# A change to a kernel

A Trainium2 kernel in Tile. Each change is traced through the code before it is run; then its result is given, and at the end why.

## The inputs

From the reference program:

~~~python
D_MODEL = 1024
BATCH = 1
SEQ = 512
DEPTH = 1
N_META = 16
CHUNK = 64
META_PAD = (-N_META) % CHUNK
DN_HEADS = 8
DN_DK = 128
DN_DV = 128
DN_QK = DN_HEADS * DN_DK
DN_VW = DN_HEADS * DN_DV
DN_CONV = 5
SC_WIDTH = 1024
SC_CONV = 3
D_FF = -(-8 * D_MODEL // (3 * 256)) * 256
RMS_EPS = 1e-6
L2_EPS = 1e-6
SPLIT_SIZES = [DN_QK, DN_QK, DN_VW, DN_VW, 2 * DN_HEADS, 2 * DN_HEADS,
               SC_WIDTH, SC_WIDTH, SC_WIDTH, D_MODEL, D_MODEL]
W_IN_COLS = sum(SPLIT_SIZES)
SPLIT_POINTS = list(np.cumsum(SPLIT_SIZES)[:-1].tolist())
DEPTH_2 = 2
EPS_RMS = 1e-6
EPS_LN = 1e-5
W_CONV = D_MODEL
CONV_K = 31
W_POOL = D_MODEL
POOL_WINDOWS = (2, 4, 8, 16)
POOL_GROUPS = len(POOL_WINDOWS)
POOL_GW = W_POOL // POOL_GROUPS
W_EVEN_IN = 3 * W_CONV + 2 * W_POOL
W_EVEN_MIX = W_CONV + W_POOL
LRU_HEADS = 12
LRU_HD = 128
W_LRU = LRU_HEADS * LRU_HD
LRU_CONV_K = 4
LRU_C = 8.0
N_EVEN = (DEPTH_2 + 1) // 2
N_ODD = DEPTH_2 // 2
_drawn_inputs = setup_inputs
def setup_inputs(seed=0):
    out = dict(first_inputs(seed))
    for name, value in second_inputs(seed + 1).items():
        if name != "x":
            out[name + "_2"] = value
    return out
def setup_inputs(seed=0):
    import zlib
    import numpy as np
    out = dict(_drawn_inputs(seed))
    spreads = {}
    factors = {'dn_norm_w': 7.421,
     'norm2_w': 3.879,
     'norm_even_2': 4.611,
     'conv_a_b_2': 8.0,
     'ln_a_g_2': 8.0,
     'ln_a_b_2': 33.067,
     'pool_b_2': 8.0,
     'norm_odd_2': 6.127,
     'b_rg_2': 64.0,
     'b_ig_2': 47.006,
     'final_norm_2': 7.984,
     'conv_c_b_2': 8.0}
    for name, (base, spread) in spreads.items():
        noise = np.random.default_rng([zlib.crc32(name.encode()), seed]).standard_normal(out[name].shape)
        drawn = base * np.exp(spread * noise) if base else spread * noise
        out[name] = __import__('jax').numpy.asarray(drawn.astype(out[name].dtype))
    for name, factor in factors.items():
        out[name] = (out[name] * factor).astype(out[name].dtype)
    return out
~~~

## The kernel

This version passes the check below. Parts that the changes do not touch are left out, as marked.

~~~python
from contextlib import ExitStack
import concourse.bass as bass
import concourse.tile as tile
from concourse import mybir
from concourse._compat import with_exitstack
F32 = mybir.dt.float32
F32R = mybir.dt.float32r
AF = mybir.ActivationFunctionType
ALU = mybir.AluOpType
ADD, SUB, MUL, MIN, MAX = ALU.add, ALU.subtract, ALU.mult, ALU.min, ALU.max
NT = 512
NM = 16
T = NT + NM
D = 1024
KD = 8
DFF = 2816
NFF = DFF // 128
NH = 8
LRU = 12
BIG = 1.0e30
NEG = -1.0e4
WIN = {"q": 0, "k": 8, "v": 16, "z": 24, "sb": 32, "sc": 40, "sx": 48, "ga": 56, "gb": 64, "ba": 72}
PCOLS = {}
# ... lines 24 to 32 left out
NPAR = _off
CCOLS = {}
_off = 0
for _n, _w in [("id", 128), ("tu", 128), ("tl", 128), ("one", 128), ("mf", 128), ("mb", 128),
               ("mm", 32), ("hm", 2), ("sel", 16), ("qs", 2), ("pfix", 4 * 16), ("zz", 1)]:
    CCOLS[_n] = _off
    _off += _w
NCON = _off
NSLOT = 67
PW = dict(norm=4, bc=6, tr=4, mask=4, lt=6, piv=0.9, asm=8, l32=5, l64=5, ms=4, chunk=9, fin=6)
HIP = 100
LAG = 3
POOL_CONV = (0, 3)
CONV = ((0, (0, 3)), (13, (1, 4, 6)), (24, (2, 5, 7)))
TAP, FILL = 1.5, 207
@with_exitstack
def tile_kernel(ctx, tc, x_in, par_in, con_in, w_in, w_dn, w_sc, w_out, w_gu, w_down,
                w_ine, w_pool, w_ok, w_oa, w_ob, w_ino, w_ri, w_ok2, w_om2, out, dbg=None):
    nc = tc.nc
    V, S, G, PE = nc.vector, nc.scalar, nc.gpsimd, nc.tensor
    dbg = dbg or {}
    cp = ctx.enter_context(tc.tile_pool(name="cp", bufs=1))
    wp = ctx.enter_context(tc.tile_pool(name="wp", bufs=3))
    gp = ctx.enter_context(tc.tile_pool(name="gp", bufs=1))
    dr = ctx.enter_context(tc.tile_pool(name="dr", bufs=1, space=bass.MemoryType.DRAM))
    pm = ctx.enter_context(tc.tile_pool(name="pm", bufs=4, space=bass.MemoryType.PSUM))
    par = cp.tile([128, NPAR], F32, name="par")
    con = cp.tile([128, NCON], F32, name="con")
    nc.scalar.dma_start(par, par_in)
    nc.scalar.dma_start(con, con_in)
    def pcol(n, i=0, w=1):
        o = PCOLS[n] + i
        return par[:, o:o + w]
    def cons(n, w, o=0):
        o += CCOLS[n]
        return con[:, o:o + w]
# ... lines 69 to 72 left out
    eps = cp.tile([128, 4], F32, name="eps")
# ... lines 74 to 77 left out
    def dump(name, ap):
        if name in dbg:
            nc.gpsimd.dma_start(dbg[name], ap)
    def hi():
        return tc.high_priority(offset=HIP)
    def slot(nm, n=NT, dt=F32):
        return gp.tile([128, T], dt, tag="g", name=nm, bufs=NSLOT)[:, :n]
    def slot3(nm, a, b, dt=F32):
        return slot(nm, a * b, dt).rearrange("p (a b) -> p a b", a=a)
    def small(nm, n):
        return gp.tile([128, 256], F32, tag="sm", name=nm, bufs=8)[:, :n]
    def small3(nm, a, b):
        return small(nm, a * b).rearrange("p (a b) -> p a b", a=a)
    def stat(nm, n=NT):
        return gp.tile([128, T], F32, tag="bc", name=nm, bufs=4)[:, :n]
    def pair(nm, n=NT):
        return slot(nm + "h", n, F32R), slot(nm + "l", n, F32R)
    def bank(nm="mm"):
        return pm.tile([128, 512], F32, tag="mm", name=nm, bufs=MMB[0])
    MMB = [4]
    last_w = [None]
    whe = [S]
    def wload(src, n, tags=("wh", "wl"), bufs=2):
        with hi():
            raw = wp.tile([128, 1024], F32, tag="wr", name="wr", bufs=4)
            last_w[0] = nc.sync.dma_start(raw[:, :n], src)
            wh = wp.tile([128, 1024], F32R, tag=tags[0], name="wh", bufs=bufs)
            wl = wp.tile([128, 1024], F32R, tag=tags[1], name="wl", bufs=bufs)
            if whe[0] is S:
                S.copy(wh[:, :n], raw[:, :n])
            else:
                V.tensor_copy(wh[:, :n], raw[:, :n])
            G.tensor_tensor(wl[:, :n], raw[:, :n], wh[:, :n].bitcast(F32), SUB)
        return wh, wl
    def mm3(ps, wt, o, xh, xl, first, last):
        wh, wl = wt
        PE.matmul(ps, wh[:, o:o + 128], xh, start=first, stop=False)
        PE.matmul(ps, wh[:, o:o + 128], xl, start=False, stop=False)
        PE.matmul(ps, wl[:, o:o + 128], xh, start=False, stop=last)
    def split(src, pr, eng=S):
        if eng is S:
            S.copy(pr[0], src)
        else:
            V.tensor_copy(pr[0], src)
        V.tensor_tensor(pr[1], src, pr[0].bitcast(F32), SUB)
    def evac(dst, p, R):
        with hi():
            V.tensor_tensor(dst, p, R, MUL)
    def dense(units, xs):
        ps = bank()
        nk = sum(k for _, k in units)
        i = 0
        for src, k in units:
            wt = wload(src, k * 128)
            for j in range(k):
                xh, xl = xs(i)
                mm3(ps, wt, j * 128, xh, xl, i == 0, i == nk - 1)
                i += 1
        return ps
    hx = [None] * KD
    def hxs(i):
        return hx[i]
    def hxx(i):
        h, l = hx[i]
        return h[:, NM:T], l[:, NM:T]
    def norm_in(k, src, gcol, n, eng=S):
        hx[k] = pair("hx", n)
        if eng is S:
            S.activation(hx[k][0], src, AF.Copy, scale=gcol)
        else:
            V.tensor_scalar(hx[k][0], src, gcol, None, MUL)
        V.scalar_tensor_tensor(hx[k][1], src, gcol, hx[k][0].bitcast(F32), MUL, SUB)
    lc = cp.tile([128, LRU], F32, name="lc")
    lt_ = cp.tile([128, LRU], F32, name="lt_")
# ... lines 152 to 157 left out
    lc2 = cp.tile([128, LRU], F32, name="lc2")
    V.tensor_scalar(lc2, lc, 2.0, None, MUL)
    yb_d = dr.tile([8, 128, NT], F32, name="yb_d")
    gr_d = dr.tile([16, NT], F32, name="gr_d")
    gm_d = dr.tile([8, NM], F32, name="gm_d")
    bm_d = dr.tile([8, NM], F32, name="bm_d")
    c1 = ExitStack()
    pd = c1.enter_context(tc.tile_pool(name="pd", bufs=4, space=bass.MemoryType.PSUM))
    def dbank(nm):
        return pd.tile([128, 512], F32, tag="dn", name=nm)
    R1 = cp.tile([128, T], F32, name="R1")
# ... lines 169 to 175 left out
    for k in range(KD):
# ... lines 177 to 180 left out
        else:
            sq = slot("sq", T)
            S.activation(sq, hr, AF.Square)
            V.tensor_tensor(acc, acc, sq, ADD)
    def proj(blk, pieces, wt=None, mk=None):
        wh, wl = wt or wload(w_in[blk], 1024)
        pss = [(mk or bank)("mm") for _ in pieces]
        for j in range(KD):
            h, l = hx[j]
            o = j * 128
            for p, (a, n) in zip(pss, pieces):
                PE.matmul(p[:, :n], wh[:, o:o + 128], h[:, a:a + n], start=(j == 0), stop=False)
                PE.matmul(p[:, :n], wh[:, o:o + 128], l[:, a:a + n], start=False, stop=False)
            for p, (a, n) in zip(pss, pieces):
                PE.matmul(p[:, :n], wl[:, o:o + 128], h[:, a:a + n], start=False, stop=(j == KD - 1))
        return [(p[:, :n], a, n) for p, (a, n) in zip(pss, pieces)]
    FULL = [(0, 264), (264, 264)]
    TAIL = [(14, 256), (270, 258)]
# ... lines 199 to 216 left out
    nega = cp.tile([128, 1], F32, name="nega")
# ... lines 218 to 231 left out
    beta = cp.tile([128, 4, 16], F32, name="beta")
    V.tensor_copy(beta[:, :, 0:8], gt[:, :, 64:72])
    V.tensor_copy(beta[:, :, 8:16], gt[:, :, 96:104])
    gc = cp.tile([128, 4, 16], F32, name="gc")
    gl = cp.tile([128, 4, 16], F32, name="gl")
# ... lines 237 to 244 left out
    eg = cp.tile([128, 4, 16], F32, name="eg")
    neg_eg = cp.tile([128, 4, 16], F32, name="neg_eg")
    bd = cp.tile([128, 4, 16], F32, name="bd")
# ... lines 248 to 262 left out
    grm = cp.tile([8, NM], F32, name="grm")
# ... lines 264 to 266 left out
    mcol = cp.tile([32, 3, 4], F32, name="mcol")
# ... lines 268 to 273 left out
    mrow = cp.tile([32, 128], F32, name="mrow")
    nc.sync.dma_start(mrow, gm_d.rearrange("(o h) t -> o (h t)", o=1).to_broadcast([32, 128]))
    mbd = cp.tile([32, 4], F32, name="mbd")
    V.tensor_tensor(mbd, mcol[:, 2, :], mcol[:, 0, :], SUB)
    S.activation(mbd, mbd, AF.Exp)
    V.tensor_tensor(mbd, mbd, mcol[:, 1, :], MUL)
    mbh = cp.tile([32, 2, 4], F32, name="mbh")
    for h in range(2):
        V.tensor_scalar(mbh[:, h, :], mbd, con[0:32, CCOLS["hm"] + h:CCOLS["hm"] + h + 1], None, MUL)
    def shifted(y, x, o, n, e, w):
        lo, hi_ = max(0, -(o + e)), min(n, x.shape[1] - o - e)
        V.scalar_tensor_tensor(y[:, lo:hi_], x[:, o + lo + e:o + hi_ + e], w, y[:, lo:hi_], MUL, ADD)
    def conv5(st, kind, j, h):
        cb = slot("cb", T)
        for p, a, n in proj(WIN[kind] + h, TAIL if kind == "q" else FULL):
            evac(cb[:, a:a + n], p, R1[:, a:a + n])
        o, n = (NM, NT) if kind == "q" else (0, T)
        y = slot("y", n)
        cw = {"q": 0, "k": 8, "v": 16}[kind] + h
        S.activation(y, cb[:, o:o + n], AF.Copy, scale=pcol("dnc", cw * 5 + 2))
        for i in (0, 1, 3, 4):
            shifted(y, cb, o, n, i - 2, pcol("dnc", cw * 5 + i))
        th = slot("th", n)
        S.activation(th, y, AF.Tanh, scale=0.5)
        V.scalar_tensor_tensor(y, th, 1.0, y, ADD, MUL)
        st[kind, j] = y
    def heads(hb, st):
        return [(5.4, lambda kind=kind, j=j: conv5(st, kind, j, 2 * hb + j)) for kind in "qkv" for j in range(2)]
    def delta(hb, st, zs):
        steps = []
        def add(w):
            def deco(f):
                steps.append((w, f))
                return f
            return deco
        nd = dr.tile([4, T], F32, name=f"nd{hb}")
        ld = dr.tile([65, 32, 32], F32, name=f"ld{hb}")
        dd = dr.tile([65, 32, 32], F32, name=f"dd{hb}")
        @add(PW["norm"])
        def _():
            pn = dbank("pn")
            pmn = dbank("pmn")
            i = 0
            for kind in "qk":
                for j in range(2):
                    s = st[kind, j]
                    n = NT if kind == "q" else T
                    sq = slot("sqq", n)
                    S.activation(sq, s, AF.Square)
                    sel = cons("sel", 4, 4 * i)
                    PE.matmul(pn[0:4, :], sel, sq[:, n - NT:n], start=(i == 0), stop=(i == 3))
                    if kind == "k":
                        PE.matmul(pmn[0:4, 0:NM], sel, sq[:, 0:NM], start=(j == 0), stop=(j == 1))
                    i += 1
            nr = slot("nr", T)[0:4]
            qs = con[0:4, CCOLS["qs"]:CCOLS["qs"] + 1]
            qb = con[0:4, CCOLS["qs"] + 1:CCOLS["qs"] + 2]
            S.activation(nr[:, NM:T], pn[0:4, :], AF.Sqrt, scale=qs, bias=qb)
            S.activation(nr[:, 0:NM], pmn[0:4, 0:NM], AF.Sqrt, scale=qs, bias=qb)
            V.reciprocal(nr, nr)
            nc.sync.dma_start(nd, nr)
        @add(PW["bc"])
        def _():
            for j in range(2):
                for i, kind in enumerate("qk"):
                    bc = stat("bc", T)
                    r = 2 * i + j
                    nc.sync.dma_start(bc, nd[r:r + 1, :].to_broadcast([128, T]))
                    if kind == "q":
                        V.tensor_tensor(st["q", j], st["q", j], bc[:, NM:T], MUL)
                    else:
                        V.tensor_tensor(st["k", j], st["k", j], bc, MUL)
        @add(PW["tr"])
        def _():
            km = small("km", 64).rearrange("p (a h t) -> p a h t", a=2, h=2)
            for j in range(2):
                G.tensor_copy(km[:, 0, j, :], st["k", j][:, 0:NM])
                G.tensor_copy(km[:, 1, j, :], st["v", j][:, 0:NM])
            st["km"] = km
            for j in range(2):
                for kind in "kv":
                    ps = dbank("trp")
                    for c in range(4):
                        PE.transpose(ps[:, c * 128:(c + 1) * 128],
                                     st[kind, j][:, NM + c * 128:NM + (c + 1) * 128], ident)
                    tk = slot3(kind + "tok", 4, 128)
                    S.copy(tk, ps.rearrange("p (c t) -> p c t", c=4))
                    st[kind + "t", j] = tk
            ps = dbank("trm")
            kmt = small3("kmt", 2, 128)[0:32]
            for i in range(2):
                PE.transpose(ps[0:32, i * 128:(i + 1) * 128], km[:, i].rearrange("p h t -> p (h t)"), ident)
            S.copy(kmt, ps[0:32, 0:256].rearrange("p (c t) -> p c t", c=2))
            st["kmt"] = kmt
        L, A, W = {}, {}, {}
        gbs = {}
        def load_g(j, d):
            gb = stat("gb")
            nc.sync.dma_start(gb, gr_d[8 * d + 2 * hb + j:8 * d + 2 * hb + j + 1, :].to_broadcast([128, NT]))
            gbs[j, d] = gb
        def products(j):
            kT, qT = st["k", j], st["q", j]
            pk = dbank("pk")
            pq = dbank("pq")
            for c in range(4):
                kc = kT[:, NM + c * 128:NM + (c + 1) * 128]
                PE.matmul(pk[:, c * 128:(c + 1) * 128], kc, kc, start=True, stop=True)
            for c in range(4):
                kc = kT[:, NM + c * 128:NM + (c + 1) * 128]
                PE.matmul(pq[:, c * 128:(c + 1) * 128], kc, qT[:, c * 128:(c + 1) * 128], start=True, stop=True)
            st["pk", j], st["pq", j] = pk, pq
        def masked(j, d):
            h = 8 * d + 2 * hb + j
            gb, pk, pq = gbs[j, d], st["pk", j], st["pq", j]
            E = slot3("E", 4, 128)
            for c in range(4):
                V.scalar_tensor_tensor(E[:, c, :], gb[:, c * 128:(c + 1) * 128], gc[:, c, h:h + 1],
                                       cons("mb" if d else "mf", 128), SUB, MIN)
            S.activation(E, E, AF.Exp)
            L[d, j] = slot3("L", 4, 128)
            for c in range(4):
                V.scalar_tensor_tensor(L[d, j][:, c, :], pk[:, c * 128:(c + 1) * 128], beta[:, c, h:h + 1],
                                       E[:, c, :], MUL, MUL)
            V.tensor_tensor(E, pq.rearrange("p (c t) -> p c t", c=4), E, MUL)
            A[d, j] = E
        for j in range(2):
            for d in range(2):
                @add(PW["mask"])
                def _(j=j, d=d):
                    load_g(j, d)
                    if d == 0:
                        products(j)
                    masked(j, d)
        @add(PW["lt"])
        def _():
            km = st["km"][:, 0].rearrange("p h t -> p (h t)")
            ps = dbank("pkm")
            PE.matmul(ps[0:32, 0:32], km, km, start=True, stop=True)
            Em = small("Em", 32)[0:32]
            Lm = small("Lm", 32)[0:32]
            V.scalar_tensor_tensor(Em, mrow[:, 32 * hb:32 * hb + 32], mcol[:, 0, hb:hb + 1],
                                   con[0:32, CCOLS["mm"]:CCOLS["mm"] + 32], SUB, MIN)
            S.activation(Em, Em, AF.Exp)
            V.scalar_tensor_tensor(Lm, ps[0:32, 0:32], mcol[:, 1, hb:hb + 1], Em, MUL, MUL)
            lt = slot3("lt", 16, 32)
            for b in range(4):
                q = slice(32 * b, 32 * b + 32)
                for j in range(2):
                    S.copy(lt[q, 4 * j:4 * j + 4], L[0, j][q, :, q])
                    V.transpose(lt[q, 8 + 4 * j:12 + 4 * j], L[1, j][q, :, q])
                nc.sync.dma_start(ld[16 * b:16 * b + 16].rearrange("n j i -> j n i"), lt[q])
            nc.sync.dma_start(ld[64:65].rearrange("n j i -> j n i"), Lm.rearrange("j (n i) -> j n i", n=1))
            lf = wp.tile([128, 1024], F32, tag="lf", name="lf", bufs=1)[0:65].rearrange("p (i c) -> p i c", i=32)
            nc.sync.dma_start(lf, ld)
            st["lf"] = lf
        def pivot(a):
            if a == 0:
                df = wp.tile([128, 1024], F32, tag="df", name="df", bufs=1)[0:65]
                V.tensor_tensor(df.rearrange("p (i c) -> p i c", i=32), st["lf"], st["lf"], SUB)
                V.memset(df[:, 0:1024:33], 1.0)
                st["df"] = df.rearrange("p (i c) -> p i c", i=32)
            lf, df = st["lf"], st["df"]
            ni = 31 - a
            tv = small3("ltmp", ni, a + 1)[0:65]
            V.tensor_tensor(tv, lf[:, a, a + 1:32].unsqueeze(2).to_broadcast([65, ni, a + 1]),
                            df[:, a:a + 1, 0:a + 1].to_broadcast([65, ni, a + 1]), MUL)
            V.tensor_tensor(df[:, a + 1:32, 0:a + 1], df[:, a + 1:32, 0:a + 1], tv, SUB)
        for a in range(31):
            steps.append((PW["piv"], lambda a=a: pivot(a)))
        @add(PW["asm"])
        def _():
            nc.sync.dma_start(dd, st["df"])
            for k in L:
                W[k] = slot3("W", 4, 128)
                G.tensor_tensor(W[k], L[k], L[k], SUB)
            D64 = slot3("D64", 8, 64)
            G.tensor_tensor(D64.rearrange("p n c -> p (n c)"), L[0, 0].rearrange("p n c -> p (n c)"),
                            L[0, 0].rearrange("p n c -> p (n c)"), SUB)
            X = slot3("X", 16, 32)
            Y = slot3("Y", 16, 32)
            Xm = small3("Xm", 2, 32)[0:32]
            for b in range(4):
                nc.sync.dma_start(X[32 * b:32 * b + 32], dd[16 * b:16 * b + 16].rearrange("n i c -> i n c"))
            nc.sync.dma_start(Xm[:, 0:1, :], dd[64:65].rearrange("n i c -> i n c"))
            V.transpose(Y, X)
            V.transpose(Xm[:, 1, :], Xm[:, 0, :])
            for b in range(4):
                q = slice(32 * b, 32 * b + 32)
                for j in range(2):
                    V.tensor_copy(W[0, j][q, :, q], Y[q, 4 * j:4 * j + 4])
                    V.tensor_copy(W[1, j][q, :, q], X[q, 8 + 4 * j:12 + 4 * j])
            for b, (src, n0) in enumerate(((X, 0), (X, 0), (Y, 8), (Y, 8))):
                q = slice(32 * b, 32 * b + 32)
                o = 32 * (b % 2)
                S.copy(D64[q, :, o:o + 32], src[q, n0:n0 + 8])
            st["X"], st["Y"], st["Xm"], st["D64"] = X, Y, Xm, D64
        def LW(M, d, n):
            return M[d, n // 4][:, n % 4, :]
        @add(PW["l32"])
        def _():
            X, Y, D64 = st["X"], st["Y"], st["D64"]
            pq = dbank("l32q")
            qv = pq[:, 0:256].rearrange("p (n c) -> p n c", n=8)
            pairs = [(0, 1, 0), (0, 3, 2), (1, 0, 1), (1, 2, 3)]
            for d, r, c in pairs:
                src = Y if d else X
                for n in range(8):
                    PE.matmul(qv[32 * r:32 * r + 32, n, :], LW(L, d, n)[32 * c:32 * c + 32, 32 * r:32 * r + 32],
                              src[32 * c:32 * c + 32, 8 * d + n, :], start=True, stop=True)
            Q = small3("Q", 8, 32)
            S.copy(Q, qv)
            pw = dbank("l32w")
            wv = pw[:, 0:256].rearrange("p (n c) -> p n c", n=8)
            dv = pq[:, 256:512].rearrange("p (n c) -> p n c", n=8)
            for d, r, c in pairs:
                src = X if d else Y
                q = slice(32 * r, 32 * r + 32)
                for n in range(8):
                    PE.matmul(wv[32 * c:32 * c + 32, n, :], Q[q, n, :], src[q, 8 * d + n, :], start=True, stop=True)
            for d, r, c in (pairs[0], pairs[3]):
                src = X if d else Y
                q = slice(32 * r, 32 * r + 32)
                for n in range(8):
                    PE.matmul(dv[q, n, :], src[q, 8 * d + n, :], Q[q, n, :], start=True, stop=True)
            for d, r, c in pairs:
                for j in range(2):
                    V.tensor_scalar(W[d, j][32 * c:32 * c + 32, :, 32 * r:32 * r + 32],
                                    wv[32 * c:32 * c + 32, 4 * j:4 * j + 4], -1.0, None, MUL)
            V.tensor_scalar(D64[32:64, :, 0:32], dv[32:64], -1.0, None, MUL)
            V.tensor_scalar(D64[64:96, :, 32:64], dv[64:96], -1.0, None, MUL)
        @add(PW["l64"])
        def _():
            D64 = st["D64"]
            pq = dbank("l64q")
            qv = pq.rearrange("p (n c) -> p n c", n=8)
            for d, r, c in ((0, 64, 0), (1, 0, 64)):
                for n in range(8):
                    PE.matmul(qv[r:r + 64, n, :], LW(L, d, n)[c:c + 64, r:r + 64], D64[c:c + 64, n, :],
                              start=True, stop=True)
            Q6 = slot3("Q6", 8, 64)
            S.copy(Q6, qv)
            pw = dbank("l64w")
            wv = pw.rearrange("p (n c) -> p n c", n=8)
            for d, r, c in ((0, 64, 0), (1, 0, 64)):
                for n in range(8):
                    PE.matmul(wv[c:c + 64, n, :], Q6[r:r + 64, n, :], LW(W, d, n)[r:r + 64, r:r + 64],
                              start=True, stop=True)
            for d, r, c in ((0, 64, 0), (1, 0, 64)):
                for j in range(2):
                    V.tensor_scalar(W[d, j][c:c + 64, :, r:r + 64], wv[c:c + 64, 4 * j:4 * j + 4], -1.0, None, MUL)
        oa = {}
        @add(PW["ms"])
        def _():
            ps = dbank("mt")
            PE.matmul(ps[0:32, 0:128], st["Xm"][:, 1, :], st["kmt"][:, 1, :], start=True, stop=True)
            vm = small3("vm", 2, 128)[0:32]
            for j in range(2):
                S.activation(vm[:, j, :], ps[0:32, 0:128], AF.Copy, scale=mbh[:, j, hb:hb + 1])
            ps = dbank("ms")
            PE.matmul(ps[:, 0:256], st["kmt"][:, 0, :], vm.rearrange("p h e -> p (h e)"), start=True, stop=True)
            ST = slot3("ST", 4, 128)
            S.copy(ST[:, 0:2, :], ps[:, 0:256].rearrange("p (h e) -> p h e", h=2))
            st["ST"] = ST
            for j in range(2):
                oa[j] = slot3("oacc", 4, 128)
        def chunk(step):
            ST = st["ST"]
            ch = [(d, j, step if d == 0 else 3 - step) for d in range(2) for j in range(2)]
            live = [i for i, (d, j, c) in enumerate(ch) if d == 0 or step > 0]
            pk = dbank("pks")
            for i in live:
                d, j, c = ch[i]
                PE.matmul(pk[:, i * 128:(i + 1) * 128], st["k", j][:, NM + c * 128:NM + (c + 1) * 128], ST[:, i, :],
                          start=True, stop=True)
            r = slot3("r", 4, 128)
            for i in live:
                d, j, c = ch[i]
                h = 8 * d + 2 * hb + j
                V.scalar_tensor_tensor(r[:, i, :], pk[:, i * 128:(i + 1) * 128], neg_eg[:, c, h:h + 1],
                                       st["vt", j][:, c, :], MUL, ADD)
            pqs = dbank("pqs")
            for i in live:
                d, j, c = ch[i]
                PE.matmul(pqs[:, i * 128:(i + 1) * 128], st["q", j][:, c * 128:(c + 1) * 128], ST[:, i, :],
                          start=True, stop=True)
            pt = dbank("pt")
            for i, (d, j, c) in enumerate(ch):
                PE.matmul(pt[:, i * 128:(i + 1) * 128], W[d, j][:, c, :],
                          r[:, i, :] if i in live else st["vt", j][:, c, :], start=True, stop=True)
            if step < 3:
                vd = slot3("vd", 4, 128)
                for i, (d, j, c) in enumerate(ch):
                    h = 8 * d + 2 * hb + j
                    S.activation(vd[:, i, :], pt[:, i * 128:(i + 1) * 128], AF.Copy, scale=bd[:, c, h:h + 1])
            vn = slot3("vn", 4, 128)
            for i, (d, j, c) in enumerate(ch):
                h = 8 * d + 2 * hb + j
                S.activation(vn[:, i, :], pt[:, i * 128:(i + 1) * 128], AF.Copy, scale=beta[:, c, h:h + 1])
            if step < 3:
                pS = dbank("pS")
                for i, (d, j, c) in enumerate(ch):
                    PE.matmul(pS[:, i * 128:(i + 1) * 128], st["kt", j][:, c, :], vd[:, i, :], start=True, stop=True)
                SN = slot3("ST", 4, 128)
                for i, (d, j, c) in enumerate(ch):
                    h = 8 * d + 2 * hb + j
                    if i in live:
                        V.scalar_tensor_tensor(SN[:, i, :], ST[:, i, :], gl[:, c, h:h + 1],
                                               pS[:, i * 128:(i + 1) * 128], MUL, ADD)
                    else:
                        S.copy(SN[:, i, :], pS[:, i * 128:(i + 1) * 128])
                st["ST"] = SN
            po = dbank("po")
            for i, (d, j, c) in enumerate(ch):
                PE.matmul(po[:, i * 128:(i + 1) * 128], A[d, j][:, c, :], vn[:, i, :], start=True, stop=True)
            for i, (d, j, c) in enumerate(ch):
                pi = po[:, i * 128:(i + 1) * 128]
                if step < 2:
                    S.copy(oa[j][:, c, :], pi)
                else:
                    V.tensor_tensor(oa[j][:, c, :], oa[j][:, c, :], pi, ADD)
            for i in live:
                d, j, c = ch[i]
                h = 8 * d + 2 * hb + j
                V.scalar_tensor_tensor(oa[j][:, c, :], pqs[:, i * 128:(i + 1) * 128], eg[:, c, h:h + 1],
                                       oa[j][:, c, :], MUL, ADD)
        for step in range(4):
            steps.append((PW["chunk"], lambda step=step: chunk(step)))
        @add(PW["fin"])
        def _():
            ss = small("ss", 8)
            junk = small("junk", 128)
            for j in range(2):
                for c in range(4):
                    S.activation(junk, oa[j][:, c, :], AF.Square, accum_out=ss[:, 4 * j + c:4 * j + c + 1])
            S.activation(ss, ss, AF.Sqrt, scale=1.0 / 128, bias=eps[:, 1:2])
            V.reciprocal(ss, ss)
            for j in range(2):
                for c in range(4):
                    V.tensor_scalar(oa[j][:, c, :], oa[j][:, c, :], ss[:, 4 * j + c:4 * j + c + 1], None, MUL)
                ps = dbank("otp")
                for c in range(4):
                    PE.transpose(ps[:, c * 128:(c + 1) * 128], oa[j][:, c, :], ident)
                z = zs[2 * hb + j]
                V.scalar_tensor_tensor(z, ps, dnw, z, MUL, MUL)
        return steps
    dnw = cp.tile([128, 1], F32, name="dnw")
    V.tensor_scalar(dnw, pcol("dnw"), 0.5, None, MUL)
    zs = [None] * 8
    def zgate(h):
        ps = dense([(w_in[WIN["z"] + h], 8)], hxx)
        z = slot("z")
        evac(z, ps, R1[:, NM:T])
        th = slot("zth")
        S.activation(th, z, AF.Tanh, scale=0.5)
        V.scalar_tensor_tensor(z, th, 1.0, z, ADD, MUL)
        zs[h] = z
    yc = [None] * 8
    def short_conv(m):
# ... lines 632 to 638 left out
        y = slot("scy")
        S.activation(y, c_[:, 2:NT + 2], AF.Copy, scale=pcol("scc", 3 * m + 1))
        for i in (0, 2):
            shifted(y, c_, 2, NT, i - 1, pcol("scc", 3 * m + i))
        ps = dense([(w_in[WIN["sb"] + m], 8)], hxx)
        b_ = slot("scb")
        evac(b_, ps, R1[:, NM:T])
        V.tensor_tensor(y, y, b_, MUL)
        yc[m] = pair("yc")
        split(y, yc[m])
    def tgate(name, m):
        ps = dense([(w_in[WIN[name] + m], 8)], hxx)
        g = slot("t" + name)
        evac(g, ps, R1[:, NM:T])
        S.activation(g, g, AF.Tanh, scale=0.5)
        return g
    def branch_b(m):
        g = tgate("gb", m)
        ps = dense([(w_sc[m], 8)], lambda i: yc[i])
        V.scalar_tensor_tensor(g, g, 1.0, ps, ADD, MUL)
        nc.sync.dma_start(yb_d[m], g)
    tga = [None] * 8
    def branch_a(m):
        tga[m] = tgate("ga", m)
    def run(steps):
        for _, f in steps:
            f()
    def weave(a, b):
        ta, tb = sum(w for w, _ in a), sum(w for w, _ in b)
        ia = ib = 0
        ca = cb = 0.0
        while ia < len(a) or ib < len(b):
            if ib >= len(b) or (ia < len(a) and ca / ta <= cb / tb):
                ca += a[ia][0]
                a[ia][1]()
                ia += 1
            else:
                cb += b[ib][0]
                b[ib][1]()
                ib += 1
    sts = [{} for _ in range(4)]
    def many(w, f, r):
        return [(w, lambda m=m: f(m)) for m in r]
    run(heads(0, sts[0]))
    weave(delta(0, sts[0], zs), many(15.8, short_conv, range(0, 2)) + many(5.2, zgate, (0, 1)) + heads(1, sts[1])
          + many(15.8, short_conv, range(2, 4)))
    weave(delta(1, sts[1], zs), many(15.8, short_conv, range(4, 6)) + many(5.2, zgate, (2, 3)) + heads(2, sts[2])
          + many(15.8, short_conv, range(6, 8)))
    weave(delta(2, sts[2], zs), many(10.4, branch_b, range(0, 2)) + many(5.2, zgate, (4, 5)) + heads(3, sts[3])
          + many(10.4, branch_b, range(2, 4)))
    weave(delta(3, sts[3], zs), many(5.2, zgate, (6, 7)) + many(10.4, branch_b, range(4, 8))
          + many(5.2, branch_a, range(8)))
    c1.close()
    pm2 = ctx.enter_context(tc.tile_pool(name="pm2", bufs=4, space=bass.MemoryType.PSUM))
    nb = [0]
    def bank(nm="mm"):
        nb[0] += 1
        if nb[0] % 2:
            return pm2.tile([128, 512], F32, tag="mm2", name=nm, bufs=4)
        return pm.tile([128, 512], F32, tag="mm", name=nm, bufs=4)
    def dense_all(src_k, src_m, xs, done):
# ... lines 700 to 706 left out
        for m in range(KD):
# ... lines 708 to 711 left out
            done(m, pss[m])
    og = [None] * 8
    for h in range(8):
        og[h] = pair("og")
        split(zs[h], og[h])
        dump(f"og{h}", zs[h])
    mg = [None] * 8
    for m in range(8):
        ps = dense([(w_dn[m], 8)], lambda i: og[i])
        g = tga[m]
        yb = stat("ybr")
# ... lines 723 to 725 left out
        V.tensor_tensor(g, g, yb, ADD)
        mg[m] = pair("mg")
        split(g, mg[m])
        dump(f"mg{m}", g)
    res = [None] * KD
    class Norm:
        def __init__(self, square=True):
            self.acc = None
            self.square = square
        def add(self, src):
            if self.acc is None:
                self.acc = stat("acc")
                if self.square:
                    S.activation(self.acc, src, AF.Square)
                else:
                    V.tensor_copy(self.acc, src)
                return
            if self.square:
                sq = slot("sq")
                S.activation(sq, src, AF.Square)
            else:
                sq = src
            V.tensor_tensor(self.acc, self.acc, sq, ADD)
        def total(self):
            ps = bank("rs")
            PE.matmul(ps, ones, self.acc, start=True, stop=True)
            return ps
        def rstd(self, e=0):
            R = stat("R")
            S.activation(R, self.total(), AF.Sqrt, scale=1.0 / D, bias=eps[:, e:e + 1])
            V.reciprocal(R, R)
            return R
    nm = Norm()
    for m in range(KD):
        ps = dense([(w_out[m], 8)], lambda i: mg[i])
        res[m] = slot("res")
        with tc.issue_after(last_w[0].ins):
            nc.sync.dma_start(res[m], x_in[:, m, NM:T])
        V.scalar_tensor_tensor(res[m], ps, 0.5, res[m], MUL, ADD)
        norm_in(m, res[m], pcol("n2", m), NT, V)
        nm.add(res[m])
        dump(f"h1{m}", res[m])
    R = nm.rstd()
    ff = [None] * NFF
    for f in range(NFF):
        pg = dense([(w_gu[f], 8)], hxs)
        pu = dense([(w_gu[NFF + f], 8)], hxs)
        g = slot("g")
        evac(g, pg, R)
        S.activation(g, g, AF.Silu)
        u = slot("u")
        evac(u, pu, R)
        V.tensor_tensor(u, u, g, MUL)
        ff[f] = pair("ff")
        split(u, ff[f])
    gfe = cp.tile([128, 8], F32, name="gfe")
    V.tensor_tensor(gfe, pcol("nf", 0, 8), pcol("ne", 0, 8), MUL)
    nm = Norm()
    for m in range(KD):
        ps = dense([(w_down[m][:, 0:1024], 8), (w_down[m][:, 1024:2048], 8), (w_down[m][:, 2048:2816], 6)],
                   lambda i: ff[i])
        V.tensor_tensor(res[m], ps, res[m], ADD)
        norm_in(m, res[m], gfe[:, m:m + 1], NT, V)
        nm.add(res[m])
        dump(f"h2{m}", res[m])
    R = nm.rstd()
    nm = Norm()
    for m in range(KD):
        V.scalar_tensor_tensor(res[m], res[m], pcol("nf", m), R, MUL, MUL)
        nm.add(res[m])
    R3 = nm.rstd()
    V.tensor_tensor(R, R, R3, MUL)
    cae = cp.tile([128, 8 * 31], F32, name="cae")
# ... lines 799 to 801 left out
    def glu(m):
        ps = dense([(w_ine[8 + m], 8)], hxs)
        g = slot("glu")
        evac(g, ps, R)
        S.activation(g, g, AF.Tanh, scale=0.5)
        ps = dense([(w_ine[m], 8)], hxs)
        v = slot("val")
        evac(v, ps, R)
        V.scalar_tensor_tensor(v, g, 1.0, v, ADD, MUL)
        ug[m] = v
    def tap(m, i):
# ... lines 813 to 816 left out
        elif m in POOL_CONV:
            p = stat("tp")
            S.activation(p[:, i:], ug[m][:, :NT - i], AF.Copy, scale=w)
            G.tensor_tensor(ua[m][:, i:], ua[m][:, i:], p[:, i:], ADD)
        else:
            shifted(ua[m], ug[m], 0, NT, -i, w)
        if i == 30:
            usum.add(ua[m])
    sa = [None] * 8
    def agate(m):
        ps = dense([(w_ine[16 + m], 8)], hxs)
        sa[m] = slot("sa")
        evac(sa[m], ps, R)
        S.activation(sa[m], sa[m], AF.Silu)
    yb = [None] * 8
    dl = [None] * 8
    wpl = [None]
    def pooled(m):
# ... lines 835 to 840 left out
        for i in range(g + 1):
            s_ = slot("pq")
            e = 1 << i
            V.tensor_copy(s_[:, 0:e], cur[:, 0:e])
            V.tensor_tensor(s_[:, e:], cur[:, e:], cur[:, :NT - e], ADD)
            cur = s_
        d = slot("pd")
        V.scalar_tensor_tensor(d, cur, 1.0 / w, vb, MUL, SUB)
        V.tensor_tensor(d[:, 0:16], cur[:, 0:16], cons("pfix", 16, 16 * g), MUL)
        V.tensor_tensor(d[:, 0:16], d[:, 0:16], vb[:, 0:16], SUB)
        dl[m] = pair("dp")
        split(d, dl[m])
    pbs = cp.tile([128, 8], F32, name="pbs")
    V.tensor_tensor(pbs, pcol("pb", 0, 8), pcol("ps", 0, 8), MUL)
    def poolout(m):
        g = m // 2
        if m % 4 == 0:
            wpl[0] = wload(w_pool[m // 4], 1024, ("lf", "df"), 1)
        ps = dense([(w_ine[32 + m], 8)], hxs)
        pp = bank()
# ... lines 861 to 867 left out
        V.tensor_tensor(y, y, bg, MUL)
        yb[m] = pair("yb")
        split(y, yb[m])
    def out_b(m):
        ps = dense([(w_ob[m], 8)], lambda i: yb[i])
        V.tensor_tensor(res[m], ps, res[m], ADD)
    taps = []
    for start, ms in CONV:
# ... lines 876 to 888 left out
    nm = Norm()
# ... lines 890 to 901 left out
    nm = Norm()
    def out_a(m, ps):
        V.tensor_tensor(res[m], ps, res[m], ADD)
        norm_in(m, res[m], pcol("no", m), NT, V)
        nm.add(res[m])
        dump(f"h3{m}", res[m])
    dense_all(w_ok, w_oa, lambda i: ya[i], out_a)
    R = nm.rstd()
    yo, xc, xp, uu, ww, go = ([None] * LRU for _ in range(6))
    wri = [None]
    def lru_in(n):
        ps = dense([(w_ino[n], 8)], hxs)
        xb = slot("xb")
        evac(xb, ps, R)
        x = slot("xc")
        S.activation(x, xb, AF.Identity, scale=pcol("cc", 4 * n + 3), bias=pcol("ccb", n))
        for i in range(3):
            shifted(x, xb, 0, NT, i - 3, pcol("cc", 4 * n + i))
        xc[n], xp[n] = x, pair("xp")
        split(x, xp[n])
    def lru_gates(n):
        if n % 4 == 0:
            wri[0] = wload(w_ri[:, n * 256:n * 256 + 1024], 1024, ("lf", "df"), 1)
        o = 256 * (n % 4)
        pr, pi = bank(), bank()
        mm3(pr, wri[0], o, xp[n][0], xp[n][1], True, True)
        mm3(pi, wri[0], o + 128, xp[n][0], xp[n][1], True, True)
        uu[n] = slot("u")
        S.activation(uu[n], pr, AF.Sigmoid, bias=pcol("brg", n))
        i_ = slot("ig")
        S.activation(i_, pi, AF.Sigmoid, bias=pcol("big", n))
        V.tensor_tensor(xc[n], i_, xc[n], MUL)
    def lru_scan(ns):
        for n in ns:
            ww[n] = slot("w")
            S.activation(ww[n], uu[n], AF.Exp, scale=lc2[:, n:n + 1])
            S.activation(uu[n], uu[n], AF.Tanh, scale=lc[:, n:n + 1])
        for n in ns:
            S.activation(uu[n], uu[n], AF.Sqrt, scale=-0.25)
        for n in ns:
            V.scalar_tensor_tensor(uu[n], ww[n], 1.0, uu[n], ADD, MUL)
            V.tensor_tensor(xc[n], xc[n], uu[n], MUL)
            V.tensor_tensor_scan(uu[n], ww[n], xc[n], 0.0, MUL, ADD)
    def lru_gate(n):
        ps = dense([(w_ino[LRU + n], 8)], hxs)
        g = go[n] = slot("og")
        evac(g, ps, R)
        th = slot("oth")
        S.activation(th, g, AF.Tanh, scale=0.5)
        V.scalar_tensor_tensor(g, th, 1.0, g, ADD, MUL)
    def lru_out(n):
        V.tensor_tensor(uu[n], uu[n], go[n], MUL)
        yo[n] = pair("yo")
        split(uu[n], yo[n], V)
    for n in range(LRU + LAG):
        if n < LRU:
            lru_in(n)
        else:
            lru_gate(n - LRU)
        if n >= LAG:
# ... lines 962 to 971 left out
    nm = Norm()
    def out_o(m, ps):
        V.tensor_tensor(res[m], ps, res[m], ADD)
        nm.add(res[m])
        dump(f"h4{m}", res[m])
    dense_all(w_ok2, w_om2, lambda i: yo[i], out_o)
    ps = bank("rs")
    R = stat("R")
# ... lines 980 to 984 left out
    for m in range(KD):
        V.scalar_tensor_tensor(res[m], res[m], pcol("nz", m), R, MUL, MUL)
        (nc.sync if m % 2 else nc.scalar).dma_start(out[:, m, :], res[m])
def pack(inputs):
    import numpy as np
    f = {k: np.asarray(v) for k, v in inputs.items()}
    def blocks(w):
        k, n = w.shape
        return np.ascontiguousarray(
            w.reshape(k // 128, 128, n // 128, 128).transpose(2, 1, 0, 3).reshape(n // 128, 128, k))
    def pairs(b):
        n, _, k = b.shape
        return np.ascontiguousarray(b.reshape(n // 2, 2, 128, k).transpose(0, 2, 1, 3).reshape(n // 2, 128, 2 * k))
    def cols(v, *tail):
        v = np.asarray(v)
        return v.reshape(v.shape[0] // 128, 128, -1).transpose(1, 0, 2).reshape(128, -1)
    h = np.concatenate([f["meta_tokens"], f["x"][0]], 0)
    x = np.ascontiguousarray(h.T.reshape(8, 128, T).transpose(1, 0, 2))
    def rows8(a):
        o = np.zeros((128, 1), np.float32)
        o[0:8, 0] = a[0]
        o[32:40, 0] = a[1]
        return o
# ... lines 1008 to 1022 left out
    def put(n, a):
        cv[:a.shape[0], CCOLS[n]:CCOLS[n] + a.shape[1]] = a
# ... lines 1025 to 1070 left out
_ORDER = ["x", "par", "con", "w_in", "w_dn", "w_sc", "w_out", "w_gu", "w_down",
          "w_ine", "w_pool", "w_ok", "w_oa", "w_ob", "w_ino", "w_ri", "w_ok2", "w_om2"]
def kernel(**inputs):
# ... lines 1074 to 1079 left out
    for name in _ORDER:
        a = np.ascontiguousarray(packed[name])
        arrays[f"in_{name}"] = a
        args.append(nc.dram_tensor(f"in_{name}", a.shape, mybir.dt.from_np(a.dtype), kind="ExternalInput").ap())
    args.append(nc.dram_tensor("out_0", (128, KD, NT), F32, kind="ExternalOutput").ap())
# ... lines 1085 to 1090 left out
~~~

## The check

Each version is built for the chip and then run in the instruction-level simulator with its race detector on. The run must end, and the outputs must be finite and agree with the reference within bounds. A version can fail by a data race, a semaphore race, a deadlock, NaN or inf, wrong values, a read of memory that it has not written, or a refusal by the build. The simulator fills memory that was never written with NaN and refuses most reads of bytes that still belong to an earlier tile. Tile gives a tile its slot at its first write; tiles of one tag take their slots in the order in which the code first writes them, while other ready work may be reordered; a deadlock over slots is found when the kernel is built. The race detector takes semaphore waits and drains, with what follows from them, as order. Queue order serves between TensorE's matmuls and transposes, except in the row-tile case below; on another engine it does not order a compute instruction's write after an earlier compute instruction's read, whatever the distance. It also counts as data races, when nothing orders them, two engines on one PSUM bank and 32-partition quadrant, reads included; two matmuls from different row tiles of one tiling mode into one bank and quadrant; and two Pool instructions in which different Q7 cores both read or both write the same 16 partitions, the cores being counted from each operand's start partition. A wait on an engine's compute instruction covers its earlier compute instructions. Most reads of SBUF or PSUM bytes last written under another tensor's name are refused, padding included.

## Change 1, to the kernel above

~~~diff
--- before.py
+++ after.py
@@ -38,7 +38,7 @@
     CCOLS[_n] = _off
     _off += _w
 NCON = _off
-NSLOT = 67
+NSLOT, NDSLOT = 49, 19
 PW = dict(norm=4, bc=6, tr=4, mask=4, lt=6, piv=0.9, asm=8, l32=5, l64=5, ms=4, chunk=9, fin=6)
 HIP = 100
 LAG = 3
@@ -82,16 +82,20 @@
         return tc.high_priority(offset=HIP)
     def slot(nm, n=NT, dt=F32):
         return gp.tile([128, T], dt, tag="g", name=nm, bufs=NSLOT)[:, :n]
-    def slot3(nm, a, b, dt=F32):
-        return slot(nm, a * b, dt).rearrange("p (a b) -> p a b", a=a)
+    def slot3(nm, a, b):
+        return slot(nm, a * b).rearrange("p (a b) -> p a b", a=a)
+    def dslot(nm, n=NT, dt=F32):
+        return gp.tile([128, T], dt, tag="d", name=nm, bufs=NDSLOT)[:, :n]
+    def dslot3(nm, a, b):
+        return dslot(nm, a * b).rearrange("p (a b) -> p a b", a=a)
     def small(nm, n):
         return gp.tile([128, 256], F32, tag="sm", name=nm, bufs=8)[:, :n]
     def small3(nm, a, b):
         return small(nm, a * b).rearrange("p (a b) -> p a b", a=a)
     def stat(nm, n=NT):
         return gp.tile([128, T], F32, tag="bc", name=nm, bufs=4)[:, :n]
-    def pair(nm, n=NT):
-        return slot(nm + "h", n, F32R), slot(nm + "l", n, F32R)
+    def pair(nm, n=NT, mk=slot):
+        return mk(nm + "h", n, F32R), mk(nm + "l", n, F32R)
     def bank(nm="mm"):
         return pm.tile([128, 512], F32, tag="mm", name=nm, bufs=MMB[0])
     MMB = [4]
@@ -318,14 +322,14 @@
                 for j in range(2):
                     s = st[kind, j]
                     n = NT if kind == "q" else T
-                    sq = slot("sqq", n)
+                    sq = dslot("sqq", n)
                     S.activation(sq, s, AF.Square)
                     sel = cons("sel", 4, 4 * i)
                     PE.matmul(pn[0:4, :], sel, sq[:, n - NT:n], start=(i == 0), stop=(i == 3))
                     if kind == "k":
                         PE.matmul(pmn[0:4, 0:NM], sel, sq[:, 0:NM], start=(j == 0), stop=(j == 1))
                     i += 1
-            nr = slot("nr", T)[0:4]
+            nr = dslot("nr", T)[0:4]
             qs = con[0:4, CCOLS["qs"]:CCOLS["qs"] + 1]
             qb = con[0:4, CCOLS["qs"] + 1:CCOLS["qs"] + 2]
             S.activation(nr[:, NM:T], pn[0:4, :], AF.Sqrt, scale=qs, bias=qb)
@@ -356,7 +360,7 @@
                     for c in range(4):
                         PE.transpose(ps[:, c * 128:(c + 1) * 128],
                                      st[kind, j][:, NM + c * 128:NM + (c + 1) * 128], ident)
-                    tk = slot3(kind + "tok", 4, 128)
+                    tk = dslot3(kind + "tok", 4, 128)
                     S.copy(tk, ps.rearrange("p (c t) -> p c t", c=4))
                     st[kind + "t", j] = tk
             ps = dbank("trm")
@@ -385,12 +389,12 @@
         def masked(j, d):
             h = 8 * d + 2 * hb + j
             gb, pk, pq = gbs[j, d], st["pk", j], st["pq", j]
-            E = slot3("E", 4, 128)
+            E = dslot3("E", 4, 128)
             for c in range(4):
                 V.scalar_tensor_tensor(E[:, c, :], gb[:, c * 128:(c + 1) * 128], gc[:, c, h:h + 1],
                                        cons("mb" if d else "mf", 128), SUB, MIN)
             S.activation(E, E, AF.Exp)
-            L[d, j] = slot3("L", 4, 128)
+            L[d, j] = dslot3("L", 4, 128)
             for c in range(4):
                 V.scalar_tensor_tensor(L[d, j][:, c, :], pk[:, c * 128:(c + 1) * 128], beta[:, c, h:h + 1],
                                        E[:, c, :], MUL, MUL)
@@ -415,7 +419,7 @@
                                    con[0:32, CCOLS["mm"]:CCOLS["mm"] + 32], SUB, MIN)
             S.activation(Em, Em, AF.Exp)
             V.scalar_tensor_tensor(Lm, ps[0:32, 0:32], mcol[:, 1, hb:hb + 1], Em, MUL, MUL)
-            lt = slot3("lt", 16, 32)
+            lt = dslot3("lt", 16, 32)
             for b in range(4):
                 q = slice(32 * b, 32 * b + 32)
                 for j in range(2):
@@ -443,14 +447,12 @@
         @add(PW["asm"])
         def _():
             nc.sync.dma_start(dd, st["df"])
-            for k in L:
-                W[k] = slot3("W", 4, 128)
-                G.tensor_tensor(W[k], L[k], L[k], SUB)
-            D64 = slot3("D64", 8, 64)
+            W.update(L)
+            D64 = dslot3("D64", 8, 64)
             G.tensor_tensor(D64.rearrange("p n c -> p (n c)"), L[0, 0].rearrange("p n c -> p (n c)"),
                             L[0, 0].rearrange("p n c -> p (n c)"), SUB)
-            X = slot3("X", 16, 32)
-            Y = slot3("Y", 16, 32)
+            X = dslot3("X", 16, 32)
+            Y = dslot3("Y", 16, 32)
             Xm = small3("Xm", 2, 32)[0:32]
             for b in range(4):
                 nc.sync.dma_start(X[32 * b:32 * b + 32], dd[16 * b:16 * b + 16].rearrange("n i c -> i n c"))
@@ -510,7 +512,7 @@
                 for n in range(8):
                     PE.matmul(qv[r:r + 64, n, :], LW(L, d, n)[c:c + 64, r:r + 64], D64[c:c + 64, n, :],
                               start=True, stop=True)
-            Q6 = slot3("Q6", 8, 64)
+            Q6 = dslot3("Q6", 8, 64)
             S.copy(Q6, qv)
             pw = dbank("l64w")
             wv = pw.rearrange("p (n c) -> p n c", n=8)
@@ -531,11 +533,11 @@
                 S.activation(vm[:, j, :], ps[0:32, 0:128], AF.Copy, scale=mbh[:, j, hb:hb + 1])
             ps = dbank("ms")
             PE.matmul(ps[:, 0:256], st["kmt"][:, 0, :], vm.rearrange("p h e -> p (h e)"), start=True, stop=True)
-            ST = slot3("ST", 4, 128)
+            ST = dslot3("ST", 4, 128)
             S.copy(ST[:, 0:2, :], ps[:, 0:256].rearrange("p (h e) -> p h e", h=2))
             st["ST"] = ST
             for j in range(2):
-                oa[j] = slot3("oacc", 4, 128)
+                oa[j] = dslot3("oacc", 4, 128)
         def chunk(step):
             ST = st["ST"]
             ch = [(d, j, step if d == 0 else 3 - step) for d in range(2) for j in range(2)]
@@ -545,7 +547,7 @@
                 d, j, c = ch[i]
                 PE.matmul(pk[:, i * 128:(i + 1) * 128], st["k", j][:, NM + c * 128:NM + (c + 1) * 128], ST[:, i, :],
                           start=True, stop=True)
-            r = slot3("r", 4, 128)
+            r = dslot3("r", 4, 128)
             for i in live:
                 d, j, c = ch[i]
                 h = 8 * d + 2 * hb + j
@@ -561,11 +563,11 @@
                 PE.matmul(pt[:, i * 128:(i + 1) * 128], W[d, j][:, c, :],
                           r[:, i, :] if i in live else st["vt", j][:, c, :], start=True, stop=True)
             if step < 3:
-                vd = slot3("vd", 4, 128)
+                vd = dslot3("vd", 4, 128)
                 for i, (d, j, c) in enumerate(ch):
                     h = 8 * d + 2 * hb + j
                     S.activation(vd[:, i, :], pt[:, i * 128:(i + 1) * 128], AF.Copy, scale=bd[:, c, h:h + 1])
-            vn = slot3("vn", 4, 128)
+            vn = dslot3("vn", 4, 128)
             for i, (d, j, c) in enumerate(ch):
                 h = 8 * d + 2 * hb + j
                 S.activation(vn[:, i, :], pt[:, i * 128:(i + 1) * 128], AF.Copy, scale=beta[:, c, h:h + 1])
@@ -573,7 +575,7 @@
                 pS = dbank("pS")
                 for i, (d, j, c) in enumerate(ch):
                     PE.matmul(pS[:, i * 128:(i + 1) * 128], st["kt", j][:, c, :], vd[:, i, :], start=True, stop=True)
-                SN = slot3("ST", 4, 128)
+                SN = dslot3("ST", 4, 128)
                 for i, (d, j, c) in enumerate(ch):
                     h = 8 * d + 2 * hb + j
                     if i in live:
@@ -758,7 +760,7 @@
     nm = Norm()
     for m in range(KD):
         ps = dense([(w_out[m], 8)], lambda i: mg[i])
-        res[m] = slot("res")
+        res[m] = dslot("res")
         with tc.issue_after(last_w[0].ins):
             nc.sync.dma_start(res[m], x_in[:, m, NM:T])
         V.scalar_tensor_tensor(res[m], ps, 0.5, res[m], MUL, ADD)
@@ -767,6 +769,8 @@
         dump(f"h1{m}", res[m])
     R = nm.rstd()
     ff = [None] * NFF
+    def fpair():
+        return [wp.tile([128, 1024], F32R, tag=t, name="ff" + t, bufs=1)[:, :NT] for t in ("lf", "df")]
     for f in range(NFF):
         pg = dense([(w_gu[f], 8)], hxs)
         pu = dense([(w_gu[NFF + f], 8)], hxs)
@@ -776,7 +780,7 @@
         u = slot("u")
         evac(u, pu, R)
         V.tensor_tensor(u, u, g, MUL)
-        ff[f] = pair("ff")
+        ff[f] = pair("ff", NT, dslot) if f % 4 == 1 and f < 20 else fpair() if f in (20, 21) else pair("ff")
         split(u, ff[f])
     gfe = cp.tile([128, 8], F32, name="gfe")
     V.tensor_tensor(gfe, pcol("nf", 0, 8), pcol("ne", 0, 8), MUL)
@@ -825,7 +829,7 @@
     sa = [None] * 8
     def agate(m):
         ps = dense([(w_ine[16 + m], 8)], hxs)
-        sa[m] = slot("sa")
+        sa[m] = dslot("sa")
         evac(sa[m], ps, R)
         S.activation(sa[m], sa[m], AF.Silu)
     yb = [None] * 8
@@ -944,9 +948,9 @@
             V.tensor_tensor_scan(uu[n], ww[n], xc[n], 0.0, MUL, ADD)
     def lru_gate(n):
         ps = dense([(w_ino[LRU + n], 8)], hxs)
-        g = go[n] = slot("og")
+        g = go[n] = dslot("og")
         evac(g, ps, R)
-        th = slot("oth")
+        th = dslot("oth")
         S.activation(th, g, AF.Tanh, scale=0.5)
         V.scalar_tensor_tensor(g, th, 1.0, g, ADD, MUL)
     def lru_out(n):
~~~

### Trace

1. The hunks, in order.
 - `NSLOT` 67 becomes 49, and `NDSLOT` = 19 is new.
 - `dslot`/`dslot3` are new makers on tag "d". `slot3` loses `dt`, and `pair` gains `mk`.
 - In `delta`: sqq, nr, tok, E, L, lt, D64, X, Y, Q6, ST, oacc, r, vd, vn and SN move to "d".
 - `asm`: the zeroed W tiles go, and `W.update(L)` makes W and L the same tiles.
 - `res` moves to "d".
 - `fpair` is new: two tiles in `wp`, tags "lf" and "df", `bufs=1`.
 - `ff[f]` takes a pair from "d", from `fpair` or from "g".
 - `sa`, `go` and `oth` move to "d".

2. Space. 49 + 19 = 68 slots against 67, each T * 4 = 528 * 4 = 2112 bytes. Growth is 2112 bytes per partition. Part of the tile list is left out, so no total can be formed, and the growth is small. "lf" and "df" are already [128, 1024] at 4 bytes, so `fpair` adds nothing.

3. Does sharing W with L destroy an operand? In `asm`, `V.tensor_copy(W[0, j][q, :, q], ...)` overwrites the diagonal 32-blocks. Their L values were read earlier by the `lt` copies and transposes. D64 reads L[0,0] on Pool before that write in code order, so Tile adds the write-after-read wait. In `l32`, d=0, r=1, c=0 reads L rows 0:32, columns 32:64, and later writes W at rows 0:32, columns 32:64, the same block after its read. The write takes `wv`, which depends on Q, which depends on those matmuls. The other pairs, (0,3,2), (1,0,1) and (1,2,3), behave alike. In `l64`, d=0 reads rows 0:64, columns 64:128 and writes the same block after Q6 and `wv`.

4. What of the blocks that were zero in the old W? L is `pk * beta * E` with E = exp(min(.., mask)). The constant NEG = -1.0e4 suggests masked entries whose exponential underflows to 0, though the lines that fill `mf` and `mb` are left out. The passing code sends diagonal blocks of L to a triangular inversion, and the off-diagonal blocks read sit on one side for each direction. Given that mask, the opposite blocks are 0 and equal the old zero fill. This closes as far as the printed lines go.

5. Does "d" deadlock in `delta`? After masking: tok 4, E (as A) 4, L 4 = 12. With lt, 13. In `asm`: D64, X, Y = 15. Q6 comes after X and Y are last read. In a middle chunk: 12 + ST 1 + oacc 2 = 15, then r, vd, vn, SN make at most 19, which fits. X, Y, D64 and Q6 have no reads after `l64`, so their releases wait on nothing in the chunk. At step 3 there is no vd or SN. The next head pair's sqq waits for releases of finished work only.

6. Does "g" at 49 close a cycle while weaving? In the third weave, at the last conv of `heads(3)`: hx 16, yc 16, zs 6, q and k of `sts[2]` 4, q/k/v built so far 5, then cb, y, th 3 = 50. One allocation may have to wait for a q or k of delta(2). The chunks that release them take slots only from "d" and banks from "dn", and z already exists. They do not need the waiting tile, so this is a stall and not a cycle.

7. "d" in the later parts. `res` 8 + `ff` at f = 1, 5, 9, 13, 17, five pairs = 10, gives 18 of 19. With `sa`: 8 + 8 = 16. For `go` the calls are partly in left-out lines, so nothing is settled there.

8. "g" in the feed-forward. NFF = 2816 / 128 = 22. f in 20, 21 goes to `fpair` and five go to "d", so 15 pairs = 30 are in "g". With hx 16 that is 46, and g and u make 48 of 49. It fits.

9. Now `fpair`. For f = 20 the first condition fails on `f < 20`, so `fpair()` takes one "lf" and one "df" tile. For f = 21, 21 % 4 == 1 but `f < 20` fails, so `fpair()` again takes one "lf" and one "df" tile. Each tag has `bufs=1`. Is ff[20] released before ff[21] is first written? The first write of ff[21] is `S.copy(pr[0], src)` in `split`, into "lf". It needs every reader of ff[20][0] finished.

10. The last readers of ff[20] are the `mm3` calls with i = 20 in the `w_down` loop, for m = 0 to 7. Could all eight run before ff[21] exists? PSUM has 8 banks in `pm` and `pm2`, so banks alone would not forbid eight open groups if matmuls were reordered. The weights do. The third unit, `w_down[m][:, 2048:2816]`, holds i = 16 to 21 in one wh and one wl tile, and those tags have `bufs=2`. For m = 0 that tile stays held until the i = 21 matmul. For m = 1 the third tile takes the other slot and stays held too. For m = 2 the first wh tile then has no slot.

11. The cycle is therefore: the i = 21 matmul of m = 0 needs ff[21]; ff[21] needs the "lf" slot of ff[20]; that slot needs the i = 20 matmul of m = 7; its weights need wh slots freed by the i = 21 matmuls of m = 0 and 1. The "df" tile closes the same loop. No reordering breaks it.

12. Is an earlier tile of these tags at fault? The last "lf" and "df" tiles of `delta(3)` are read by the pivots and the `dd` DMA, long before. ff[20] gets its slots freely. `wload(w_pool..)`, which also uses these tags, comes later in the code.

13. Other points on `fpair`: the tiles are F32R in SBUF, written by ScalarE and VectorE and read by TensorE over `[:, :NT]` only, all of which `split` writes. These operands are legal.

14. Weighing: the W/L sharing, the 19 "d" slots and the 49 "g" slots close on the printed lines. The two live pairs on single-buffer tags "lf" and "df" form a slot cycle on every schedule, and it would be found when the kernel is built, before any value is computed. The forecast is a deadlock.

Verdict before the run: it deadlocks (chance of passing: 3 in 100).

### Result

The version deadlocked.

~~~text
DeadlockException: Deadlock detected!
Tile fflf_9296 (needed by I-9298, InstTensorCopy from kernel.py::123) is waiting for a slot of tag 'lf' of pool 'wp' (bufs=1); all of that tag's slots are held by fflf_9224.
Tile wh_9490 (needed by I-9492, InstTensorCopy from kernel.py::111) is waiting for a slot of tag 'wh' (without tag= or offset=, a tile's tag is its name) of pool 'wp' (bufs=2); all of that tag's slots are held by wh_9365, wh_9457.
Tile wr_9611 (needed by I-9612, InstDMACopy from kernel.py::107) is waiting for a slot of tag 'wr' (without tag= or offset=, a tile's tag is its name) of pool 'wp' (bufs=4); all of that tag's slots are held by wr_9488, wr_9518, wr_9548, wr_9581.
If the tiles on a line above must be live at the same time, raise bufs= for their tag or give some of them another tag.
  line 1089, in kernel: with tile.TileContext(nc, schedule_with_timeline_sim=True) as tc:
~~~

## Trying a fix

Step 11 found it: `fflf_9296` is the `lf` tile of `ff[21]`, `fflf_9224` that of `ff[20]`, and `wh_9365`, `wh_9457` hold `wh`. Both pairs need separate storage; each tile has 1024 columns, so `lf` can hold one pair and `df` the other, leaving "g" and "d" unchanged.

~~~diff
--- before.py
+++ after.py
@@ -770,6 +770,7 @@
     R = nm.rstd()
     ff = [None] * NFF
-    def fpair():
-        return [wp.tile([128, 1024], F32R, tag=t, name="ff" + t, bufs=1)[:, :NT] for t in ("lf", "df")]
+    def fpair(t):
+        w = wp.tile([128, 1024], F32R, tag=t, name="ff" + t, bufs=1)
+        return w[:, :NT], w[:, NT:2 * NT]
     for f in range(NFF):
         pg = dense([(w_gu[f], 8)], hxs)
@@ -781,5 +782,5 @@
         evac(u, pu, R)
         V.tensor_tensor(u, u, g, MUL)
-        ff[f] = pair("ff", NT, dslot) if f % 4 == 1 and f < 20 else fpair() if f in (20, 21) else pair("ff")
+        ff[f] = pair("ff", NT, dslot) if f % 4 == 1 and f < 20 else fpair(("lf", "df")[f - 20]) if f in (20, 21) else pair("ff")
         split(u, ff[f])
     gfe = cp.tile([128, 8], F32, name="gfe")
~~~

Each single-buffer tag now serves one live pair, so `ff[21]` no longer waits for `ff[20]`. The halves are 2 * 512 = 1024 columns, all written by `split`, at no extra space. In the down loop "g" needs at most 30 + 16 + 1 = 47 of 49. The risk lies later: the convolution and recurrent parts, partly left out, may exceed 49 "g" or 19 "d" slots. The shared W/L tiles have yet to be checked by values. A pass is likely. Chance of passing: 77 in 100.

The patched version passed the check.

The pass shows that `ff[20]` and `ff[21]` now live together, one tile to a tag, and that the slots suffice where lines are left out, though the patched version was not run on a chip. The patch cures the fault and gives up no part of the change. The shared W and L passed only together with the rest, and no hunk was run alone.

## Why change 1 failed

The rule is that a tag's slot returns only after the last reader of its tile, so two tiles cannot share a tag with `bufs=1` where the last reader of the first cannot run before a reader of the second. Here the i = 20 matmul of m = 7 cannot get its weights while the i = 21 matmuls of m = 0 and 1 hold both slots of `wh`. The message does not state the rule, but the held slots that it lists fit it. Before the change every `ff` pair came from tag "g" with 67 slots, so no `ff` pair had to wait for the release of another `ff` pair.

On a chip. The build stops while the instructions are being ordered, so no program exists and nothing reaches a chip.

The trace in hindsight. The forecast was right, by the right cause. Steps 9 to 11 decided it, and the message adds the wr queue. Step 9 names the wrong term for f = 20: 20 % 4 is 0, so the condition fails at `f % 4 == 1` already, before `f < 20` is read; the branch taken is the same.

Step 6 overcounts by one. Its list adds up to 50, but cb and th need not be held together: th is first written from the finished y, after the last `shifted` has read cb, so th can take the slot that cb frees. The need at that point is 49, which fits, and the step's conclusion that there is no cycle does not change.

Steps 2, 4 and 7 rested on left-out lines. The patched version settles them as far as the check reaches: it fits in memory, the shared W and L give right values, and the 19 "d" slots suffice. It keeps the weave that step 6 reads, so that step's conclusion is borne out as well.

To carry over. When a change moves long-lived tiles onto a tag with few slots, count how many of its tiles must be live together and compare that with `bufs`. Where a tile has to wait for a slot, check whether the last reader of the tile that holds it needs anything, such as a weight slot, that stays held until an instruction that needs the waiting tile has run.
